# A change to a kernel

A Trainium2 kernel in Tile for eight cores. Each change is traced through the code before it is run; then its result is given, and at the end why.

## The inputs

From the reference program:

~~~python
D_MODEL = 1024
BATCH = 1
SEQ = 512
DEPTH = 2
HEAD_DIM = 64
ROPE_THETA = 10000.0
NORM_EPS = 1e-6
PLE_DIM = 256
BLOCK = 128
A_HEADS = 8
IDX_HEADS = 8
IDX_DIM = 64
TOPK_MAX = 256
B_HEADS = 8
B_KV_HEADS = 2
B_WINDOW = 128
C_HEADS = 8
C_PATTERNS = ((128, 1), (512, 4), (2048, 16))
D_HEADS = 4
D_QK_DIM = 64
D_V_DIM = 128
A_WIDTH = A_HEADS * HEAD_DIM
B_WIDTH = B_HEADS * HEAD_DIM
C_WIDTH = C_HEADS * HEAD_DIM
D_WIDTH = D_HEADS * D_V_DIM
EVEN_SPLITS = (A_WIDTH, HEAD_DIM, HEAD_DIM, IDX_HEADS * IDX_DIM, IDX_DIM, IDX_HEADS, A_WIDTH,
               B_WIDTH, B_KV_HEADS * HEAD_DIM, B_KV_HEADS * HEAD_DIM, B_WIDTH)
ODD_SPLITS = (C_WIDTH, C_WIDTH, C_WIDTH, C_WIDTH,
              D_HEADS * 2 * D_QK_DIM, D_HEADS * 2 * D_QK_DIM, D_WIDTH, D_WIDTH)
kernel_name = 'hybrid_dsa_swa_dilated_diff_trunk'
~~~

The reference program's inputs, by name, type and shape, before any split over the cores:

~~~text
x: bfloat16 [1, 512, 1024]
p: bfloat16 [2, 1, 512, 256]
norm_gain: bfloat16 [2, 1024]
w_in_even: bfloat16 [1, 1024, 3016]
w_out_even: bfloat16 [1, 1024, 1024]
a_q_gain: bfloat16 [1, 64]
a_k_gain: bfloat16 [1, 64]
idx_k_gain: bfloat16 [1, 64]
b_q_gain: bfloat16 [1, 64]
b_k_gain: bfloat16 [1, 64]
b_sinks: bfloat16 [1, 8]
w_in_odd: bfloat16 [1, 1024, 4096]
w_out_odd: bfloat16 [1, 1024, 1024]
c_q_gain: bfloat16 [1, 64]
c_k_gain: bfloat16 [1, 64]
d_q_gain: bfloat16 [1, 64]
d_k_gain: bfloat16 [1, 64]
d_lambda_q1: bfloat16 [1, 64]
d_lambda_k1: bfloat16 [1, 64]
d_lambda_q2: bfloat16 [1, 64]
d_lambda_k2: bfloat16 [1, 64]
d_subln_gain: bfloat16 [1, 128]
ple_norm_gain: bfloat16 [2, 1024]
w_ple_gate: bfloat16 [2, 1024, 1024]
w_ple_proj: bfloat16 [2, 256, 1024]
~~~

## The kernel

This version passes the check below.

~~~python
import math
import numpy as np
import concourse.bass as bass
from concourse import mybir
NCORE = 8
SEQ = 512
TOK = 64
EPS = 1e-6
NEG = -1e30
NIT = 9
LAMBDA_INIT = 0.8 - 0.6 * math.exp(-0.3)
AX = ("core_a", "core_b", "hbm")
def input_shard_spec():
    return {"x": (None, AX, None), "p": (None, None, AX, None)}
def _rope_tables():
    half = 32
    inv = 10000.0 ** (-np.arange(half, dtype=np.float64) / half)
    ang = np.arange(SEQ, dtype=np.float64)[:, None] * inv[None]
    c, s = np.cos(ang), np.sin(ang)
    return (
        np.concatenate([c, c], 1).astype(np.float32),
        np.concatenate([-s, s], 1).astype(np.float32),
    )
def _core_tables():
    cos, sin = _rope_tables()
    small = np.zeros((NCORE, 128, 133), np.float32)
    big = np.zeros((NCORE, 128, 512 + 192), np.float32)
    keys = np.arange(SEQ)
    for r in range(NCORE):
        tok = r * TOK + np.arange(128) % TOK
        small[r, :, 0:64] = cos[tok]
        small[r, :, 64:128] = sin[tok]
        small[r, :, 128] = 1.0 - (r % 2)
        small[r, :, 129] = r % 2
        small[r, :, 130] = 1 + np.arange(128) // 64
        small[r, :, 131] = 3 + np.arange(128) // 64
        big[r, :, 0:512] = np.where(keys[None] <= tok[:, None], 0.0, -4.0)
        kpos = r * TOK - 128 + np.arange(192)
        d = tok[:, None] - kpos[None]
        ok = (d >= 0) & (d < 128) & (kpos[None] >= 0)
        big[r, :, 512:704] = np.where(ok, 0.0, NEG)
    return small, big
def _shared_tables():
    cos, sin = _rope_tables()
    bias = np.zeros((128, 1024), np.float32)
    q = np.arange(128)
    for pos in range(4):
        diff = 3 - pos
        d = diff * 128 + q[:, None] - q[None, :]
        cnt = (
            ((d >= 0) & (d <= 128)).astype(int)
            + ((d >= 0) & (d % 4 == 0)).astype(int)
            + ((d >= 0) & (d % 16 == 0)).astype(int)
        )
        bias[:, pos * 128 : (pos + 1) * 128] = np.where(
            cnt > 0, 8.0 * np.log(np.maximum(cnt, 1)), NEG
        )
        bias[:, 512 + pos * 128 : 512 + (pos + 1) * 128] = np.where(d >= 0, 0.0, NEG)
    rope = np.zeros((128, 2, 4, 64), np.float32)
    for t in range(4):
        rope[:, 0, t] = cos[t * 128 : (t + 1) * 128]
        rope[:, 1, t] = sin[t * 128 : (t + 1) * 128]
    return bias, rope.reshape(128, 512)
def kernel(tc, ins, outs):
    nc = tc.nc
    F32, BF, H = mybir.dt.float32, mybir.dt.bfloat16, mybir.dt.float16
    ACT = mybir.ActivationFunctionType
    OP = mybir.AluOpType
    X = mybir.AxisListType.X
    V, S, G, T = nc.vector, nc.scalar, nc.gpsimd, nc.tensor
    groups = [list(range(NCORE))]
    pid_sp = nc.sync.partition_id()
    pid_v = nc.vector.partition_id()
    small_np, big_np = _core_tables()
    bias_np, rope_np = _shared_tables()
    small_d = nc.inline_tensor(small_np.reshape(NCORE * 128, 133), name="c_small")
    big_d = nc.inline_tensor(big_np.reshape(NCORE * 128, 704), name="c_big")
    bias_d = nc.inline_tensor(bias_np, name="c_bias")
    rope_d = nc.inline_tensor(rope_np, name="c_rope")
    fold_np = np.equal.outer(np.arange(128) % 64, np.arange(128) % 64).astype(np.float32)
    ident_np = np.eye(128, dtype=np.float32)
    misc_d = nc.inline_tensor(
        np.concatenate([ident_np, fold_np, np.ones((128, 128), np.float32)], 1), name="c_misc"
    )
    from contextlib import ExitStack
    es = ExitStack()
    with es:
        cp = es.enter_context(tc.sbuf_pool(name="const", bufs=1))
        wp = es.enter_context(tc.sbuf_pool(name="work", bufs=2))
        pz = es.enter_context(tc.psum_pool(name="pz", bufs=2))
        ps = es.enter_context(tc.psum_pool(name="ps", bufs=2))
        pt = es.enter_context(tc.psum_pool(name="pt", bufs=2))
        po = es.enter_context(tc.psum_pool(name="po", bufs=2))
        def ct(shape, dt, name, tag=None):
            return cp.tile(shape, dt, name=name, tag=tag or name)
        S.preload_act_table_set("natural_log_exp_and_others")
        xt = ct([128, 1024], BF, "xt")
        xv = ins["x"][0]
        nc.sync.dma_start(out=xt[0:64, :], in_=xv)
        misc = ct([128, 384], F32, "misc")
        nc.scalar.dma_start(out=misc[:], in_=misc_d[:])
        gains = ct([32, 128], BF, "gains")
        nc.scalar.dma_start(out=gains[0:16, :], in_=ins["norm_gain"].rearrange("d (c p) -> (d c) p", p=128))
        nc.scalar.dma_start(out=gains[16:32, :], in_=ins["ple_norm_gain"].rearrange("d (c p) -> (d c) p", p=128))
        nc.sync.dma_start(out=xt[64:128, :], in_=xv)
        g6 = ct([128, 11, 64], BF, "g6")
        def gload(eng, lst):
            for i, nm in lst:
                eng.dma_start(out=g6[:, i, :], in_=ins[nm][0].partition_broadcast(128))
        gload(nc.scalar, [(1, "a_k_gain"), (2, "idx_k_gain"), (4, "b_k_gain")])
        we = ins["w_in_even"][0].rearrange("(c p) n -> p c n", p=128)
        gate_src = [None]
        def wload(ap, n, name, tag=None):
            t = ct([128, ap.shape[1], n], BF, name, tag)
            if gate_src[0] is not None:
                G.tensor_copy(t[0:1, 0, 0:1], gate_src[0])
            nc.sync.dma_start(out=t[:], in_=ap)
            return t
        wkv = wload(we[:, :, 512:640], 128, "wkv")
        wik = wload(we[:, :, 1152:1224], 72, "wik")
        w2 = wload(we[:, :, 2248:2504], 256, "w2")
        small = ct([128, 133], F32, "small")
        nc.sync.dma_start(out=small[:], in_=small_d[bass.ds(pid_sp * 128, 128), :])
        wiq = wload(we[:, :, 640:1152], 512, "wiq")
        big = ct([128, 704], F32, "big")
        nc.sync.dma_start(out=big[:], in_=big_d[bass.ds(pid_sp * 128, 128), :])
        gload(nc.sync, [(0, "a_q_gain"), (3, "b_q_gain")])
        wbq = wload(we[:, :, 1736:2248], 512, "wbq")
        sink = ct([128, 8], BF, "sink")
        lamv = ct([128, 4, 64], BF, "lamv")
        subg = ct([128, 1], BF, "subg")
        pin = ct([64, 2, 256], BF, "pin")
        nc.sync.dma_start(out=sink[:], in_=ins["b_sinks"][0].partition_broadcast(128))
        waq = wload(we[:, :, 0:512], 512, "waq")
        wgt = ct([128, 8, 2, 512], BF, "wgt")
        wgate = [None, None]
        wproj = [None, None]
        wod = ins["w_in_odd"][0].rearrange("(c p) n -> p c n", p=128)
        w5 = ct([128, 8, 448], BF, "w5")
        bias1 = ct([128, 1024], F32, "bias1")
        rope1 = ct([128, 2, 4, 64], F32, "rope1")
        later = {}
        def gate_loads(i):
            wgate[i] = wload(ins["w_ple_gate"][i].rearrange("(c p) n -> p c n", p=128), 1024, f"wg{i}", ("wg0", "woe")[i])
            wproj[i] = wload(ins["w_ple_proj"][i].rearrange("(c p) n -> p c n", p=128), 1024, f"wp{i}", ("wp0", "w2")[i])
        def loads_b(src):
            gate_src[0] = src
            G.tensor_copy(wgt[0:1, 0, 0, 0:1], src)
            nc.sync.dma_start(out=wgt[:, :, 1, :], in_=we[:, :, 2504:3016])
            nc.sync.dma_start(out=wgt[:, :, 0, :], in_=we[:, :, 1224:1736])
            gate_src[0] = None
            later["woe"] = wload(ins["w_out_even"][0].rearrange("(c p) n -> p c n", p=128), 1024, "woe")
            nc.sync.dma_start(out=pin[:], in_=ins["p"].rearrange("d b t n -> t (d b) n"))
            gate_loads(0)
            gload(nc.sync, [(5, "c_q_gain"), (6, "d_q_gain"), (7, "c_k_gain"), (8, "d_k_gain")])
            for i, nm in enumerate(["d_lambda_q1", "d_lambda_k1", "d_lambda_q2", "d_lambda_k2"]):
                nc.sync.dma_start(out=lamv[:, i, :], in_=ins[nm][0].partition_broadcast(128))
            nc.sync.dma_start(out=subg[:], in_=ins["d_subln_gain"][0].unsqueeze(1))
            for i, off in enumerate([0, 2048, 512, 2560, 1024]):
                nc.sync.dma_start(out=w5[:, :, i * 64 : i * 64 + 64], in_=wod[:, :, bass.ds(pid_sp * 64 + off, 64)])
            nc.sync.dma_start(out=w5[:, :, 320:448], in_=wod[:, :, bass.ds((pid_sp // 2) * 128 + 3072, 128)])
            nc.sync.dma_start(out=rope1[:].rearrange("p a t d -> p (a t d)"), in_=rope_d[:])
            nc.sync.dma_start(out=bias1[:], in_=bias_d[:])
        def loads_c():
            later["wcg"] = wload(wod[:, :, 1536:2048], 512, "wcg", "waq")
            later["wdg"] = wload(wod[:, :, 3584:4096], 512, "wdg", "wbq")
            later["woo"] = wload(ins["w_out_odd"][0].rearrange("(c p) n -> p c n", p=128), 1024, "woo", "wgt")
            gate_loads(1)
        identb = ct([128, 128], BF, "identb")
        identh = ct([128, 128], H, "identh")
        onesb = ct([128, 128], BF, "onesb")
        V.tensor_copy(identb[:], misc[:, 0:128])
        S.copy(identh[:], misc[:, 0:128])
        V.tensor_copy(onesb[:], misc[:, 256:384])
        fold = misc[:, 128:256]
        foldb = ct([128, 128], BF, "foldb")
        V.tensor_copy(foldb[:], fold)
        epsc = ct([128, 1], F32, "epsc")
        G.memset(epsc[:], EPS)
        def rsqrt(out, v, scale=1.0, bias=None, newton=False):
            ln = wp.tile(list(out.shape), F32, name="ln", tag="ln%d" % out.shape[1])
            S.activation(ln[:], v, ACT.Ln, scale=scale, bias=0.0 if bias is None else bias)
            S.activation(out, ln[:], ACT.Exp, scale=-0.5)
            if newton:
                V.scalar_tensor_tensor(ln[:], out, -0.5, out, OP.mult, OP.mult)
                V.tensor_tensor(ln[:], ln[:], v, OP.mult)
                V.scalar_tensor_tensor(out, ln[:], 1.5, out, OP.add, OP.mult)
        ones32 = misc[:, 256:384]
        ptx = pt.tile([128, 8, 64], BF, name="ptx", tag="pt")
        for c in range(8):
            T.transpose(ptx[:, c, :], xt[0:64, c * 128 : (c + 1) * 128], identb[0:64, 0:64])
        ptg = pt.tile([128, 32], BF, name="ptg", tag="pt")
        T.transpose(ptg[:], gains[:], identb[0:32, 0:32])
        gT = ct([128, 4, 8], F32, "gT")
        V.tensor_copy(gT[:].rearrange("p a c -> p (a c)"), ptg[:])
        xT = ct([128, 8, 64], F32, "xT")
        S.copy(xT[:], ptx[:])
        xg = wp.tile([128, 8, 64], F32, name="xg", tag="f512", bufs=1)
        V.tensor_tensor(xg[:], ptx[:], gT[:, 0, :].unsqueeze(2).to_broadcast([128, 8, 64]), OP.mult)
        hhi = ct([128, 8, 64], H, "hhi")
        hlo = ct([128, 8, 64], H, "hlo")
        S.copy(hhi[:], xg[:])
        V.tensor_tensor(hlo[:], xg[:], hhi[:], OP.subtract)
        sqj = wp.tile([128, 1024], BF, name="sqj", tag="P")
        ssx = ct([128, 1], F32, "ssx")
        S.activation(sqj[:], xt[:], ACT.Square, accum_out=ssx[:])
        ms = ct([128, 1], F32, "ms")
        V.tensor_scalar(ms[:], ssx[:], 1.0 / 1024, EPS, OP.mult, OP.add)
        ep = ct([128, 1], F32, "ep")
        V.tensor_scalar(ep[:], ms[:], EPS, None, OP.mult)
        rx = ct([128, 1], F32, "rx")
        rsqrt(rx[:], ms[:], newton=True)
        cosr = small[:, 0:64]
        sinr = small[:, 64:128]
        kg = ct([128, 2, 64], F32, "kg")
        G.tensor_copy(kg[0:64, 0, :], g6[0:64, 1, :])
        G.tensor_copy(kg[64:128, 0, :], g6[64:128, 2, :])
        G.tensor_copy(kg[:, 1, :], g6[:, 4, :])
        def tab2(gtile):
            return lambda sl: gtile[:, sl]
        tk = ct([128, 2, 64], F32, "tkc"), ct([128, 2, 64], F32, "tks")
        for s in range(2):
            G.tensor_tensor(tk[0][:, s, :], cosr, kg[:, s, :], OP.mult)
            G.tensor_tensor(tk[1][:, s, 0:32], sinr[:, 0:32], kg[:, s, 32:64], OP.mult)
            G.tensor_tensor(tk[1][:, s, 32:64], sinr[:, 32:64], kg[:, s, 0:32], OP.mult)
        def bc(ap, n):
            return ap.unsqueeze(1).to_broadcast([ap.shape[0], n, ap.shape[1]])
        def norm_rope_hl(z, nh, cg, sg, norm, name, mode, E):
            if norm:
                sq = wp.tile([128, nh, 64], F32, name="sq", tag="sq")
                S.activation(sq[:], z, ACT.Square)
            t1 = wp.tile([128, nh, 64], F32, name="t1", tag="t1")
            t2 = wp.tile([128, nh, 64], F32, name="t2", tag="t2")
            E.tensor_tensor(t1[:], z, cg, OP.mult)
            E.tensor_tensor(t2[:, :, 0:32], z[:, :, 32:64], sg[:, :, 0:32], OP.mult)
            E.tensor_tensor(t2[:, :, 32:64], z[:, :, 0:32], sg[:, :, 32:64], OP.mult)
            E.tensor_tensor(t1[:], t1[:], t2[:], OP.add)
            if norm:
                ss = wp.tile([128, nh], F32, name="ss", tag="ss")
                V.tensor_reduce(ss[:], sq[:], X, OP.add)
                rs = wp.tile([128, nh], F32, name="rs", tag="rs")
                V.tensor_scalar(ss[:], ss[:], 1.0 / 64, ep[:], OP.mult, OP.add)
                rsqrt(rs[:], ss[:], newton=True)
                yield
                E.tensor_tensor(t1[:], t1[:], rs[:].unsqueeze(2).to_broadcast([128, nh, 64]), OP.mult)
            w = 192 if mode == "q" else 128
            o = wp.tile([128, nh, w], H, name=name, tag="qhl")
            S.copy(o[:, :, 0:64], t1[:])
            if mode == "q":
                S.copy(o[:, :, 128:192], t1[:])
            E.tensor_tensor(o[:, :, 64:128], t1[:], o[:, :, 0:64], OP.subtract)
            return o
        def drain(g):
            try:
                while True:
                    next(g)
            except StopIteration as e:
                return e.value
        hl = (hhi, hlo)
        def proj(out_fn, rhs_fn):
            for c in range(8):
                for i in range(2):
                    for hf in range(2):
                        T.matmul(
                            out_fn(hf),
                            lhsT=hl[i][:, c, :],
                            rhs=rhs_fn(hf, c),
                            start=(c == 0 and i == 0),
                            stop=(c == 7 and i == 1),
                        )
        zk = pz.tile([128, 512], F32, name="zk", tag="z")
        proj(lambda hf: zk[hf * 64 : hf * 64 + 64, 0:64], lambda hf, c: (wik if hf else wkv)[:, c, 0:64])
        proj(
            lambda hf: zk[hf * 64 : hf * 64 + 64, 128:132],
            lambda hf, c: wik[:, c, 64:72].rearrange("p (j e) -> p e j", e=2)[:, hf],
        )
        proj(lambda hf: zk[hf * 64 : hf * 64 + 64, 64:128], lambda hf, c: w2[:, c, 64 * hf : 64 * hf + 64])
        iw = ct([128, 4], F32, "iw")
        V.tensor_copy(iw[:], zk[:, 128:132])
        kq = drain(norm_rope_hl(zk[:, 0:128].rearrange("p (s d) -> p s d", d=64), 2, tk[0][:], tk[1][:], True, "kq", "k", V))
        ptk = pt.tile([128, 2, 128], H, name="ptk", tag="pt")
        for s in range(2):
            T.transpose(ptk[:, s, :], kq[:, s, :], identh[:])
        kTo = ct([128, 256], H, "kTo")
        V.tensor_copy(kTo[:], ptk[:].rearrange("p s t -> p (s t)"))
        kTa = ct([128, 10, 4, 64], H, "kTa")
        G.memset(kTa[:, 0:2], 0.0)
        kdst = kTa[:, 2:10].rearrange("p r a t -> p r (a t)")
        with tc.collective(replica_groups=groups, shared_outs=[kdst], sems=1) as cc:
            (recv,) = cc.sems
            inc = cc.remote_dma_broadcast_einops(kdst, kTo[:], remote_sem=recv, repeat="R p f -> S p R f")
            cc.wait_inc(recv, 16, acquire=[kdst])
        zv = pz.tile([128, 512], F32, name="zv", tag="z")
        for off, n, w, wo in ((0, 64, wkv, 64), (64, 128, w2, 128)):
            for c in range(8):
                T.matmul(zv[0:64, off : off + n], lhsT=hhi[:, c, :], rhs=w[:, c, wo : wo + n], start=(c == 0), stop=(c == 7))
        vo = ct([64, 192], H, "vo")
        V.tensor_scalar(vo[:], zv[0:64, 0:192], rx[0:64, :], None, OP.mult)
        va = ct([128, 4, 64], H, "va")
        vb = ct([64, 10, 128], H, "vb")
        G.memset(vb[:, 0:2], 0.0)
        with tc.collective(replica_groups=groups, shared_outs=[va[:], vb[:, 2:10]], sems=2) as cc:
            r1, r2 = cc.sems
            cc.remote_dma_broadcast_einops(va[:], vo[:, 0:64], remote_sem=r1, repeat="R (j i) f -> S (R i) j f", sizes={"j": 4, "i": 16})
            cc.remote_dma_broadcast_einops(vb[:, 2:10], vo[:, 64:192], remote_sem=r2, repeat="R p f -> S p R f")
            cc.wait_inc(r1, 16, acquire=[va[:]])
            cc.wait_inc(r2, 16, acquire=[vb[:, 2:10]])
        taq = ct([128, 64], F32, "taqc"), ct([128, 64], F32, "taqs")
        tbq = ct([128, 64], F32, "tbqc"), ct([128, 64], F32, "tbqs")
        for tb, gi in ((taq, 0), (tbq, 3)):
            G.tensor_tensor(tb[0][:], cosr, g6[:, gi, :], OP.mult)
            G.tensor_tensor(tb[1][:, 0:32], sinr[:, 0:32], g6[:, gi, 32:64], OP.mult)
            G.tensor_tensor(tb[1][:, 32:64], sinr[:, 32:64], g6[:, gi, 0:32], OP.mult)
        def qproj(w, off, name):
            z = pz.tile([128, 512], F32, name="z" + name, tag="z")
            proj(
                lambda hf: z[hf * 64 : hf * 64 + 64, 0:256],
                lambda hf, c: w[:, c, off : off + 512].rearrange("p (j e d) -> p e j d", e=2, d=64)[:, hf],
            )
            return z[:, 0:256].rearrange("p (s d) -> p s d", d=64)
        def q_to_sbuf(z, name):
            zs_ = ct([128, 4, 64], F32, "zsb" + name)
            S.copy(zs_[:], z)
            return zs_[:]
        def qtrans(q, name):
            qT = ct([128, 2, 4, 128], H, name + "T")
            for f in range(2):
                tp = pt.tile([128, 4, 128], H, name="tpq", tag="pt")
                for j in range(4):
                    T.transpose(tp[:, j, :], q[:, j, f * 64 : f * 64 + 128], identh[:])
                (S.copy if f else V.tensor_copy)(qT[:, f], tp[:])
            return qT
        ziq = qproj(wiq, 0, "iq")
        zbq = qproj(wbq, 0, "bq")
        iqh = drain(norm_rope_hl(ziq, 4, bc(cosr, 4), bc(sinr, 4), False, "iq", "q", V))
        iqT = qtrans(iqh, "iq")
        loads_b(va[0:1, 0, 0:1])
        ikA = kTa[:, 2:10, 1, :]
        akA = kTa[:, 2:10, 0, :]
        acc = ct([128, 512], F32, "acc")
        for j in range(4):
            sc = ps.tile([128, 512], F32, name="sc", tag="s")
            for f in range(2):
                T.matmul(sc[:], lhsT=iqT[:, f, j, :], rhs=ikA, start=(f == 0), stop=(f == 1))
            rl = wp.tile([128, 512], F32, name="rl", tag="sm")
            S.activation(rl[:], sc[:], ACT.Relu)
            if j == 0:
                V.tensor_scalar(acc[:], rl[:], iw[:, 0:1], None, OP.mult)
            else:
                V.scalar_tensor_tensor(acc[:], rl[:], iw[:, j : j + 1], acc[:], OP.mult, OP.add)
        bqs = q_to_sbuf(zbq, "b")
        scf = ps.tile([128, 512], F32, name="scf", tag="s")
        T.matmul(scf[:], lhsT=fold, rhs=acc[:], start=True, stop=True)
        zaq = qproj(waq, 0, "aq")
        aqs = q_to_sbuf(zaq, "a")
        bm = ct([128, 1], F32, "bm")
        V.tensor_reduce(bm[:], scf[:], X, OP.max, apply_absolute_value=True)
        V.tensor_scalar(bm[:], bm[:], 1.0001, 1e-30, OP.mult, OP.add)
        V.reciprocal(bm[:], bm[:])
        zs = ct([128, 512], F32, "zs")
        V.scalar_tensor_tensor(zs[:], scf[:], bm[:], big[:, 0:512], OP.mult, OP.add)
        def sigmoid(out, z, scale=1.0):
            V.tensor_scalar(z, z, -40.0 / scale, None, OP.max)
            S.activation(out, z, ACT.Exp, scale=-scale)
            S.activation(out, out, ACT.Ln, bias=1.0)
            S.activation(out, out, ACT.Exp, scale=-1.0)
        def silu(zp, name, scale_bc=None):
            zz = wp.tile(list(zp.shape), F32, name="zz", tag="zz")
            if scale_bc is not None:
                V.tensor_tensor(zz[:], zp, scale_bc, OP.mult)
            else:
                V.tensor_copy(zz[:], zp)
            sg = ct(list(zp.shape), F32, name, {"sgc": "mlo", "sgd": "mhi"}.get(name))
            zc = wp.tile(list(zp.shape), F32, name="zc", tag="zc")
            G.tensor_copy(zc[:], zz[:])
            sigmoid(sg[:], zc[:])
            G.tensor_tensor(sg[:], sg[:], zz[:], OP.mult)
            return sg
        def gateT(w, name):
            zg = po.tile([128, 4, 64], F32, name="zg", tag="o")
            for j in range(4):
                for c in range(8):
                    T.matmul(zg[:, j, :], lhsT=w[:, c, j * 128 : (j + 1) * 128], rhs=hhi[:, c, :], start=(c == 0), stop=(c == 7))
            return silu(zg[:], name, res["rxb"][:].unsqueeze(1).to_broadcast([128, 4, 64]))
        def softmax_rows(sp, bias, n, init, perm=None):
            sm = wp.tile([128, n], F32, name="sm", tag="sm")
            m = wp.tile([128, 1], F32, name="m", tag="m")
            V.tensor_tensor_reduce(sm[:], sp, bias, 0.125, init, OP.add, OP.max, m[:])
            nm = wp.tile([128, 1], F32, name="nm", tag="nm")
            V.tensor_scalar(nm[:], m[:], -1.0, None, OP.mult)
            P = wp.tile([128, n], H, name="P", tag="P")
            den = wp.tile([128, 1], F32, name="den", tag="den")
            S.activation(P[:] if perm is None else P[:].rearrange(perm[1], **perm[2]), sm[:] if perm is None else sm[:].rearrange(perm[0], **perm[2]), ACT.Exp, bias=nm[:], accum_out=den[:])
            return P, den, nm
        def scale_rows(P, den):
            ri = wp.tile([128, 1], F32, name="ri", tag="ri")
            V.reciprocal(ri[:], den[:])
            V.tensor_scalar(P[:], P[:], ri[:], None, OP.mult)
        yT = ct([128, 8, 64], H, "yT")
        res = {}
        def side_work():
            rdiag = ct([64, 64], F32, "rdiag")
            V.tensor_scalar(rdiag[:], misc[0:64, 0:64], rx[0:64, :], None, OP.mult)
            gb = norm_rope_hl(bqs, 4, bc(tbq[0][:], 4), bc(tbq[1][:], 4), True, "bq", "q", G)
            next(gb)
            sinkf = ct([128, 4], F32, "sinkf")
            for hf in range(2):
                G.tensor_copy(
                    sinkf[hf * 64 : hf * 64 + 64, :],
                    sink[hf * 64 : hf * 64 + 64, :].rearrange("p (j e) -> p e j", e=2)[:, hf],
                )
            kw = ct([128, 3, 2, 64], H, "kw")
            V.tensor_copy(kw[:], kTa[:, bass.ds(pid_v, 3), 2:4, :])
            vw = ct([64, 3, 128], H, "vw")
            V.tensor_copy(vw[:], vb[:, bass.ds(pid_v, 3), :])
            yield
            bqh = drain(gb)
            prx = po.tile([128, 64], F32, name="prx", tag="o")
            T.matmul(prx[:], lhsT=ones32[0:64, :], rhs=rdiag[:], start=True, stop=True)
            rxb = ct([128, 64], F32, "rxb")
            res["rxb"] = rxb
            V.tensor_copy(rxb[:], prx[:])
            yield
            bqT = qtrans(bqh, "bq")
            ga = norm_rope_hl(aqs, 4, bc(taq[0][:], 4), bc(taq[1][:], 4), True, "aq", "q", G)
            next(ga)
            yield
            aqh = drain(ga)
            sgb = gateT(wgt[:, :, 1], "sgb")
            yield
            res["sga"] = gateT(wgt[:, :, 0], "sga")
            oB = po.tile([128, 4, 64], F32, name="oB", tag="o")
            def b_scores(j):
                sc = ps.tile([128, 512], F32, name="scb", tag="s")
                for f in range(2):
                    T.matmul(sc[:, 0:192], lhsT=bqT[:, f, j, :], rhs=kw[:, :, j // 2, :], start=(f == 0), stop=(f == 1))
                P, den, nm = softmax_rows(sc[:, 0:192], big[:, 512:704], 192, sinkf[:, j : j + 1])
                es_ = wp.tile([128, 1], F32, name="es_", tag="es_")
                S.activation(es_[:], sinkf[:, j : j + 1], ACT.Exp, bias=nm[:])
                return P, den, es_
            def b_scale(P, den, es_):
                V.tensor_tensor(den[:], den[:], es_[:], OP.add)
                scale_rows(P, den)
            def b_out(j, P):
                tp = pt.tile([64, 3, 128], H, name="tpb", tag="pt")
                for s in range(3):
                    T.transpose(tp[:, s, :], P[:, s * 64 : s * 64 + 64], identh[:])
                PT = wp.tile([64, 3, 128], H, name="PTb", tag="PTb")
                (S.copy if j % 2 else V.tensor_copy)(PT[:], tp[:])
                return PT
            def b_pv(j, PT):
                for hf in range(2):
                    for s in range(3):
                        T.matmul(
                            oB[hf * 64 : hf * 64 + 64, j, :],
                            lhsT=vw[:, s, (j // 2) * 64 : (j // 2) * 64 + 64],
                            rhs=PT[:, s, hf * 64 : hf * 64 + 64],
                            start=(s == 0),
                            stop=(s == 2),
                        )
            yield
            prev = None
            aqT = None
            for j in range(4):
                cur = b_scores(j)
                if prev is not None:
                    b_pv(*prev)
                yield
                b_scale(*cur)
                if j == 0:
                    res["aqT"] = qtrans(aqh, "aq")
                yield
                prev = (j, b_out(j, cur[0]))
                yield
            b_pv(*prev)
            yield
            V.tensor_tensor(yT[:, 4:8, :], sgb[:], oB[:], OP.mult)
        side = side_work()
        def fill():
            try:
                next(side)
            except StopIteration:
                pass
        ktab = small[:, 130:133]
        junk = ct([128, 512], BF, "junk")
        junk2 = ct([128, 512], BF, "junk2", "fin2")
        w = 2.0
        md = wp.tile([128, 3], F32, name="md", tag="md")
        V.tensor_scalar(md[:], ktab, w / 5, -1.0, OP.mult, OP.add)
        for k in range(NIT):
            cd = wp.tile([128, 1], F32, name="cd", tag="cd")
            ca = wp.tile([128, 1], F32, name="ca", tag="ca")
            u0 = wp.tile([128, 1], BF, name="u0", tag="u0")
            u1 = wp.tile([128, 1], BF, name="u1", tag="u1")
            S.activation(junk2[:], zs[:], ACT.Sign, scale=-1.0, bias=md[:, 1:2], accum_out=ca[:])
            V.tensor_scalar(junk[:], zs[:], md[:, 0:1], 0.0, OP.is_lt, OP.add, accum_out=cd[:])
            V.tensor_scalar(u0[:], cd[:], 384.5, None, OP.is_le)
            V.tensor_scalar(u1[:], ca[:], 256.0, None, OP.is_le)
            fs = pz.tile([128, 1], F32, name="fs", tag="z")
            T.matmul(fs[:], lhsT=foldb[:], rhs=u0[:], start=True, stop=False)
            T.matmul(fs[:], lhsT=foldb[:], rhs=u1[:], start=False, stop=True)
            bs = wp.tile([128, 3], F32, name="bs", tag="bs")
            V.scalar_tensor_tensor(bs[:], ktab, -4.0 * w / 25, md[:], OP.mult, OP.add)
            fill()
            md = wp.tile([128, 3], F32, name="md", tag="md")
            V.scalar_tensor_tensor(md[:], fs[:].to_broadcast([128, 3]), w / 5, bs[:], OP.mult, OP.add)
            w = w / 5
        lo = ct([128, 1], F32, "lo")
        hi = ct([128, 1], F32, "hi")
        V.tensor_scalar(lo[:], md[:, 2:3], -5e-7, None, OP.add)
        V.tensor_scalar(hi[:], md[:, 2:3], w + 5e-7, None, OP.add)
        mlo = ct([128, 512], BF, "mlo")
        mhi = ct([128, 512], BF, "mhi")
        need = ct([128, 1], F32, "need")
        V.tensor_scalar(mhi[:], zs[:], hi[:], 0.0, OP.is_gt, OP.add, accum_out=need[:])
        V.tensor_scalar(mlo[:], zs[:], lo[:], None, OP.is_ge)
        V.tensor_scalar(need[:], need[:], -1.0, 128.0, OP.mult, OP.add)
        pre = ct([128, 512], F32, "pre", "acc")
        V.tensor_tensor_scan(pre[:], mlo[:], mhi[:], 0.0, OP.add, OP.subtract)
        selb = ct([128, 512], BF, "selb", "junk")
        V.scalar_tensor_tensor(selb[:], pre[:], need[:], mlo[:], OP.is_le, OP.mult)
        V.tensor_tensor(selb[:], selb[:], mhi[:], OP.max)
        abias = ct([128, 512], F32, "abias", "zs")
        V.tensor_scalar(abias[:], selb[:], -1.0, -NEG, OP.add, OP.mult)
        while "aqT" not in res:
            fill()
        aqT = res["aqT"]
        oA = po.tile([128, 4, 64], F32, name="oA", tag="o")
        for j in range(4):
            sc = ps.tile([128, 512], F32, name="sca", tag="s")
            for f in range(2):
                T.matmul(sc[:], lhsT=aqT[:, f, j, :], rhs=akA, start=(f == 0), stop=(f == 1))
            P, den, nm = softmax_rows(sc[:], abias[:], 512, -3e38, perm=("p (r j i) -> p j r i", "p (j r i) -> p j r i", dict(r=8, j=4)))
            scale_rows(P, den)
            tp = pt.tile([128, 4, 128], H, name="tpa", tag="pt")
            for s in range(4):
                T.transpose(tp[:, s, :], P[:, s * 128 : s * 128 + 128], identh[:])
            PT = wp.tile([128, 4, 128], H, name="PT", tag="PT")
            S.copy(PT[:], tp[:])
            for hf in range(2):
                for s in range(4):
                    T.matmul(
                        oA[hf * 64 : hf * 64 + 64, j, :],
                        lhsT=va[:, s, :],
                        rhs=PT[:, s, hf * 64 : hf * 64 + 64],
                        start=(s == 0),
                        stop=(s == 3),
                    )
        for _ in range(40):
            fill()
        V.tensor_tensor(yT[:, 0:4, :], res["sga"][:], oA[:], OP.mult)
        loads_c()
        ptp = pt.tile([128, 4, 64], BF, name="ptp", tag="pt")
        for d in range(2):
            for c in range(2):
                T.transpose(ptp[:, d * 2 + c, :], pin[:, d, c * 128 : (c + 1) * 128], identb[0:64, 0:64])
        pT = ct([128, 4, 64], BF, "pT")
        V.tensor_copy(pT[:], ptp[:])
        def colsum_rstd(src, name):
            sq = wp.tile([128, 8, 64], BF, name="sqb", tag="sqb", bufs=1)
            S.activation(sq[:], src, ACT.Square)
            pss = ps.tile([128, 64], F32, name="pss", tag="s")
            for c in range(8):
                T.matmul(pss[:], lhsT=onesb[:], rhs=sq[:, c, :], start=(c == 0), stop=(c == 7))
            r = ct([128, 64], F32, name)
            rsqrt(r[:], pss[:], scale=1.0 / 1024, bias=epsc[:])
            return r
        def mm8(w, rhs, nk):
            o = po.tile([128, 8, 64], F32, name="mm8", tag="o")
            for n in range(8):
                for kc in range(nk):
                    T.matmul(o[:, n, :], lhsT=w[:, kc, n * 128 : (n + 1) * 128], rhs=rhs(kc), start=(kc == 0), stop=(kc == nk - 1))
            return o
        def post(i, xin, yt, wo, name):
            o = mm8(wo, lambda kc: yt[:, kc, :], 8)
            x1 = ct([128, 8, 64], F32, name + "x1", "zs")
            V.tensor_tensor(x1[:], o[:], xin, OP.add)
            hg = ct([128, 8, 64], H, name + "hg", "hg")
            V.scalar_tensor_tensor(hg[:], x1[:], 1.0 / 32, gT[:, 2 + i, :].unsqueeze(2).to_broadcast([128, 8, 64]), OP.mult, OP.mult)
            r = colsum_rstd(x1[:], name + "r")
            zg = mm8(wgate[i], lambda kc: hg[:, kc, :], 8)
            zr = wp.tile([128, 8, 64], F32, name="zr", tag="zr", bufs=1)
            V.tensor_tensor(zr[:], zg[:], r[:].unsqueeze(1).to_broadcast([128, 8, 64]), OP.mult)
            th = wp.tile([128, 8, 64], F32, name="thp", tag="thp", bufs=1)
            sigmoid(th[:], zr[:], 32.0)
            pp = mm8(wproj[i], lambda kc: pT[:, i * 2 + kc, :], 2)
            V.tensor_tensor(th[:], th[:], pp[:], OP.mult)
            x2 = ct([128, 8, 64], F32, name + "x2", ("l0x2", "aqT")[i])
            V.tensor_tensor(x2[:], th[:], x1[:], OP.add)
            return x2
        x2 = post(0, xT[:], yT, later["woe"], "l0")
        r1 = colsum_rstd(x2[:], "r1")
        xg1 = wp.tile([128, 8, 64], F32, name="xg1", tag="f512", bufs=1)
        V.tensor_tensor(xg1[:], x2[:], gT[:, 1, :].unsqueeze(2).to_broadcast([128, 8, 64]), OP.mult)
        h1 = ct([128, 8, 64], H, "h1")
        V.tensor_tensor(h1[:], xg1[:], r1[:].unsqueeze(1).to_broadcast([128, 8, 64]), OP.mult)
        hA = ct([128, 8, 512], H, "hA", "wiq")
        hdst = hA[:].rearrange("p c (r t) -> p c r t", r=8)
        with tc.collective(replica_groups=groups, shared_outs=[hdst], sems=1) as cc:
            (recv,) = cc.sems
            cc.remote_dma_broadcast_einops(hdst, h1[:], remote_sem=recv, repeat="R p c t -> S p c R t")
            cc.wait_inc(recv, 16, acquire=[hdst])
        def gate1(w, name):
            zg = po.tile([128, 4, 64], F32, name="zg1", tag="o")
            for j in range(4):
                for c in range(8):
                    T.matmul(zg[:, j, :], lhsT=w[:, c, j * 128 : (j + 1) * 128], rhs=h1[:, c, :], start=(c == 0), stop=(c == 7))
            return silu(zg[:], name)
        sgc = gate1(later["wcg"], "sgc")
        sgd = gate1(later["wdg"], "sgd")
        lj = wp.tile([128, 64], F32, name="lj", tag="lj", bufs=1)
        ls = ct([128, 2], F32, "ls")
        for i in range(2):
            V.tensor_tensor_reduce(lj[:], lamv[:, 2 * i, :], lamv[:, 2 * i + 1, :], 1.0, 0.0, OP.mult, OP.add, ls[:, i : i + 1])
        le = ct([128, 2], F32, "le")
        S.activation(le[:], ls[:], ACT.Exp)
        nlam = ct([128, 1], F32, "nlam")
        V.scalar_tensor_tensor(nlam[:], le[:, 1:2], -LAMBDA_INIT, le[:, 0:1], OP.add, OP.subtract)
        sub1 = ct([128, 1], F32, "sub1")
        V.tensor_scalar(sub1[:], subg[:], 1.0 - LAMBDA_INIT, None, OP.mult)
        t1c = ct([128, 4, 4, 64], F32, "t1c")
        t1s = ct([128, 4, 4, 64], F32, "t1s")
        for kd in range(4):
            gg = g6[:, 5 + kd, :]
            G.tensor_tensor(t1c[:, :, kd, :], rope1[:, 0], bc(gg, 4), OP.mult)
            G.tensor_tensor(t1s[:, :, kd, 0:32], rope1[:, 1, :, 0:32], bc(gg[:, 32:64], 4), OP.mult)
            G.tensor_tensor(t1s[:, :, kd, 32:64], rope1[:, 1, :, 32:64], bc(gg[:, 0:32], 4), OP.mult)
        qT1 = ct([128, 4, 128], H, "qT1", "zsbb")
        kT1 = ct([128, 4, 128], H, "kT1", "zsba")
        vc = ct([128, 4, 128], H, "vc", "sgb")
        vd = ct([128, 4, 128], H, "vd", "sga")
        for t in range(4):
            z = pz.tile([128, 512], F32, name="z1", tag="z")
            for c in range(8):
                T.matmul(z[:, 0:448], lhsT=hA[:, c, t * 128 : t * 128 + 128], rhs=w5[:, c, :], start=(c == 0), stop=(c == 7))
            zq = z[:, 0:256].rearrange("p (s d) -> p s d", d=64)
            sq = wp.tile([128, 4, 64], F32, name="sq", tag="sq")
            S.activation(sq[:], zq, ACT.Square)
            ss = wp.tile([128, 4], F32, name="ss", tag="ss")
            V.tensor_reduce(ss[:], sq[:], X, OP.add)
            rs = wp.tile([128, 4], F32, name="rs", tag="rs")
            rsqrt(rs[:], ss[:], scale=1.0 / 64, bias=epsc[:])
            t1 = wp.tile([128, 4, 64], F32, name="t1", tag="t1")
            t2 = wp.tile([128, 4, 64], F32, name="t2", tag="t2")
            V.tensor_tensor(t1[:], zq, t1c[:, t], OP.mult)
            V.tensor_tensor(t2[:, :, 0:32], zq[:, :, 32:64], t1s[:, t, :, 0:32], OP.mult)
            V.tensor_tensor(t2[:, :, 32:64], zq[:, :, 0:32], t1s[:, t, :, 32:64], OP.mult)
            G.tensor_tensor(t1[:], t1[:], t2[:], OP.add)
            qk = wp.tile([128, 4, 64], H, name="qk", tag="qk")
            V.tensor_tensor(qk[:], t1[:], rs[:].unsqueeze(2).to_broadcast([128, 4, 64]), OP.mult)
            S.activation(vc[:, t, 0:64], z[:, 256:320], ACT.Copy, scale=small[:, 128:129])
            S.activation(vc[:, t, 64:128], z[:, 256:320], ACT.Copy, scale=small[:, 129:130])
            S.copy(vd[:, t, :], z[:, 320:448])
            tp = pt.tile([128, 2, 128], H, name="tp1", tag="pt")
            for s in range(2):
                T.transpose(tp[:, s, :], qk[:, 2 * s : 2 * s + 2, :].rearrange("p a d -> p (a d)"), identh[:])
            V.tensor_copy(qT1[:, t, :], tp[:, 0, :])
            S.copy(kT1[:, t, :], tp[:, 1, :])
        a2 = ct([128, 8, 2, 64], H, "a2", "iqT")
        for t in range(4):
            n = (t + 1) * 128
            for hd in range(2):
                sc = ps.tile([128, 512], F32, name="sc1", tag="s")
                T.matmul(
                    sc[:, 0:n],
                    lhsT=qT1[hd * 64 : hd * 64 + 64, t, :],
                    rhs=kT1[hd * 64 : hd * 64 + 64, 0 : t + 1, :],
                    start=True,
                    stop=True,
                )
                b0 = hd * 512 + 512 - n
                P, den, nm = softmax_rows(sc[:, 0:n], bias1[:, b0 : b0 + n], n, -3e38)
                scale_rows(P, den)
                tp = pt.tile([128, 4, 128], H, name="tpp", tag="pt")
                for s in range(t + 1):
                    T.transpose(tp[:, s, :], P[:, s * 128 : (s + 1) * 128], identh[:])
                PT = wp.tile([128, 4, 128], H, name="PT1", tag="PT")
                (S.copy if hd else V.tensor_copy)(PT[:, 0 : t + 1, :], tp[:, 0 : t + 1, :])
                o = po.tile([128, 128], F32, name="o1", tag="o")
                vt = vd if hd else vc
                for s in range(t + 1):
                    T.matmul(o[:], lhsT=vt[:, s, :], rhs=PT[:, s, :], start=(s == 0), stop=(s == t))
                V.tensor_copy(a2[:, 2 * t : 2 * t + 2, hd, :], o[:].rearrange("p (r t) -> p r t", t=64))
        a2r = ct([128, 8, 2, 64], H, "a2r", "bqT")
        a2i = a2[:].rearrange("p s a t -> p s (a t)")
        a2o = a2r[:].rearrange("p s a t -> p s (a t)")
        with tc.collective(replica_groups=groups, shared_outs=[a2o], sems=1) as cc:
            (recv,) = cc.sems
            cc.remote_dma_broadcast_einops(a2o, a2i, remote_sem=recv, rearrange="R p S f -> S p R f")
            cc.wait_inc(recv, 16, acquire=[a2o])
        y1 = ct([128, 8, 64], H, "y1", "yT")
        rc = a2r[:].rearrange("p (j e) a t -> p e a j t", e=2)
        oc = wp.tile([128, 4, 64], F32, name="oc", tag="oc", bufs=1)
        V.tensor_tensor(oc[:], rc[:, 0, 0], rc[:, 1, 0], OP.add)
        V.tensor_tensor(y1[:, 0:4, :], oc[:], sgc[:], OP.mult)
        od = wp.tile([128, 4, 64], F32, name="od", tag="od", bufs=1)
        V.scalar_tensor_tensor(od[:], rc[:, 1, 1], nlam[:], rc[:, 0, 1], OP.mult, OP.add)
        sqd = wp.tile([128, 4, 64], BF, name="sqd", tag="sqd", bufs=1)
        S.activation(sqd[:], od[:], ACT.Square)
        pd = ps.tile([128, 256], F32, name="pd", tag="s")
        T.matmul(pd[:], lhsT=onesb[:], rhs=sqd[:].rearrange("p h t -> p (h t)"), start=True, stop=True)
        rd = wp.tile([128, 256], F32, name="rd", tag="rd", bufs=1)
        rsqrt(rd[:], pd[:], scale=1.0 / 128, bias=epsc[:])
        V.tensor_tensor(od[:], od[:], sgd[:], OP.mult)
        V.scalar_tensor_tensor(y1[:, 4:8, :], od[:], sub1[:], rd[:].rearrange("p (h t) -> p h t", t=64), OP.mult, OP.mult)
        x4 = post(1, x2[:], y1, later["woo"], "l1")
        x4b = ct([128, 8, 64], BF, "x4b", "h1")
        V.tensor_copy(x4b[:], x4[:])
        pf = pt.tile([64, 1024], BF, name="pf", tag="pt")
        for c in range(8):
            T.transpose(pf[:, c * 128 : (c + 1) * 128], x4b[:, c, :], identb[:])
        of = ct([64, 1024], BF, "of", "xt")
        V.tensor_copy(of[:, 0:512], pf[:, 0:512])
        S.copy(of[:, 512:1024], pf[:, 512:1024])
        fin = ct([64, 8, 1024], BF, "fin", "wg0")
        with tc.collective(replica_groups=groups, shared_outs=[fin[:]], sems=1) as cc:
            (recv,) = cc.sems
            cc.remote_dma_broadcast_einops(fin[:], of[:], remote_sem=recv, repeat="R p f -> S p R f")
            cc.wait_inc(recv, 16, acquire=[fin[:]])
        nc.sync.dma_start(out=outs[0][0].rearrange("(r p) n -> p r n", p=64), in_=fin[:])
~~~

## The check

Each version is built for the chip and then run in the instruction-level simulator with its race detector on. The run must end, and the outputs must be finite and agree with the reference within bounds. A version can fail by a data race, a semaphore race, a deadlock, NaN or inf, wrong values, a read of memory that it has not written, or a refusal by the build. The simulator fills memory that was never written with NaN and refuses most reads of bytes that still belong to an earlier tile. Tile gives a tile its slot at its first write; tiles of one tag take their slots in the order in which the code first writes them, while other ready work may be reordered; a deadlock over slots is found when the kernel is built. The race detector takes semaphore waits and drains, with what follows from them, as order. Queue order serves between TensorE's matmuls and transposes, except in the row-tile case below; on another engine it does not order a compute instruction's write after an earlier compute instruction's read, whatever the distance. It also counts as data races, when nothing orders them, two engines on one PSUM bank and 32-partition quadrant, reads included; two matmuls from different row tiles of one tiling mode into one bank and quadrant; and two Pool instructions in which different Q7 cores both read or both write the same 16 partitions, the cores being counted from each operand's start partition. A wait on an engine's compute instruction covers its earlier compute instructions. Most reads of SBUF or PSUM bytes last written under another tensor's name are refused, padding included.

## Change 1, to the kernel above

~~~diff
--- before.py
+++ after.py
@@ -145,10 +145,15 @@
             wproj[i] = wload(ins["w_ple_proj"][i].rearrange("(c p) n -> p c n", p=128), 1024, f"wp{i}", ("wp0", "w2")[i])
         def loads_b(src):
             gate_src[0] = src
-            G.tensor_copy(wgt[0:1, 0, 0, 0:1], src)
+            for t in (wgt[0:1, 0, 0, 0:1], wgt[0:1, 0, 1, 0:1], pin[0:1, 0, 0:1], rope1[0:1, 0, 0, 0:1], bias1[0:1, 0:1]):
+                G.tensor_copy(t, src)
+            for i in range(6):
+                G.tensor_copy(w5[0:1, 0, i * 64 : i * 64 + 1], src)
+            for i in range(5, 9):
+                G.tensor_copy(g6[0:1, i, 0:1], src)
+            G.tensor_copy(lamv[0:1, :, 0:1], src.unsqueeze(1).to_broadcast([1, 4, 1]))
             nc.sync.dma_start(out=wgt[:, :, 1, :], in_=we[:, :, 2504:3016])
             nc.sync.dma_start(out=wgt[:, :, 0, :], in_=we[:, :, 1224:1736])
-            gate_src[0] = None
             later["woe"] = wload(ins["w_out_even"][0].rearrange("(c p) n -> p c n", p=128), 1024, "woe")
             nc.sync.dma_start(out=pin[:], in_=ins["p"].rearrange("d b t n -> t (d b) n"))
             gate_loads(0)
@@ -526,17 +531,17 @@
             fill()
         aqT = res["aqT"]
         oA = po.tile([128, 4, 64], F32, name="oA", tag="o")
-        for j in range(4):
+        def a_front(j):
             sc = ps.tile([128, 512], F32, name="sca", tag="s")
             for f in range(2):
                 T.matmul(sc[:], lhsT=aqT[:, f, j, :], rhs=akA, start=(f == 0), stop=(f == 1))
-            P, den, nm = softmax_rows(sc[:], abias[:], 512, -3e38, perm=("p (r j i) -> p j r i", "p (j r i) -> p j r i", dict(r=8, j=4)))
-            scale_rows(P, den)
+            return softmax_rows(sc[:], abias[:], 512, -3e38, perm=("p (r j i) -> p j r i", "p (j r i) -> p j r i", dict(r=8, j=4)))
+        def a_tr(P):
             tp = pt.tile([128, 4, 128], H, name="tpa", tag="pt")
             for s in range(4):
                 T.transpose(tp[:, s, :], P[:, s * 128 : s * 128 + 128], identh[:])
-            PT = wp.tile([128, 4, 128], H, name="PT", tag="PT")
-            S.copy(PT[:], tp[:])
+            return tp
+        def a_pv(j, PT):
             for hf in range(2):
                 for s in range(4):
                     T.matmul(
@@ -546,6 +551,17 @@
                         start=(s == 0),
                         stop=(s == 3),
                     )
+        with tc.manual_schedule(engines={mybir.EngineType.DVE, mybir.EngineType.Activation, mybir.EngineType.PE}):
+            fr = {0: a_front(0), 1: a_front(1)}
+            for j in range(4):
+                P, den, nm = fr.pop(j)
+                scale_rows(P, den)
+                tp = a_tr(P)
+                if j + 2 < 4:
+                    fr[j + 2] = a_front(j + 2)
+                PT = wp.tile([128, 4, 128], H, name="PT", tag="PT")
+                (V.tensor_copy if j % 2 else S.copy)(PT[:], tp[:])
+                a_pv(j, PT)
         for _ in range(40):
             fill()
         V.tensor_tensor(yT[:, 0:4, :], res["sga"][:], oA[:], OP.mult)
~~~

### Trace

1. Hunks, in order.
 - Hunk 1, in `loads_b`: one-element Pool copies of `src` = `va[0:1, 0, 0:1]` go into `wgt` (both halves), `pin`, `rope1`, `bias1`, `w5` (six columns), `g6` (rows 5..8) and `lamv` (four elements). `gate_src[0] = None` goes, so every later `wload` also begins with a Pool copy: woe, wg0, wp0, then wcg, wdg, woo, wg1, wp1.
 - Hunk 2: the A loop is split into `a_front` (tags "s", "sm", "m", "nm", "P", "den"), `a_tr` (tag "pt") and `a_pv` (bank of `oA`).
 - Hunk 3: a `manual_schedule` over DVE, Activation and PE runs two fronts ahead, calls front j+2 between `a_tr(P)` and the PT copy of trip j, and sends the odd PT copies to VectorE.

2. Hunk 1, shapes and bytes. `src` is [1,1] in H. The targets `wgt[0:1, 0, 1, 0:1]`, `pin[0:1, 0, 0:1]`, `rope1[0:1, 0, 0, 0:1]`, `bias1[0:1, 0:1]` and `w5[0:1, 0, i*64:i*64+1]` are all [1,1] in SBUF. The `lamv` copy has target [1,4,1] and source [1,1,1] broadcast to [1,4,1]. A dtype-changing copy on GpSimd in SBUF breaks no rule.
 Does every seeded byte get real data later? `w5` columns 0,64,...,256 fall in the five 64-wide DMAs and column 320 in the last one. `g6` 5..8, `lamv` 0..3, `pin`, `rope1`, `bias1` and both `wgt` halves are each written whole by a DMA. The seed never survives.

3. Hunk 1, order. Who writes `va` before the copies read it? The collective does, and `cc.wait_inc(r1, 16, acquire=[va[:]])` precedes the call of `loads_b`. No later line writes `va`, so the reads in `loads_c` also hold. The seed and the DMA over it are a write after a write on one tile, which Tile tracks.
 Do the Pool copies touch 16 partitions through two cores? Each starts at partition 0, so core 0 serves them. Other Pool operands that include partition 0 start there too. Closed by the `[0:1, ...]` starts.

4. Hunk 1, slots. In `loads_c`, `wg1` has tag "woe", whose earlier tile is read only later, by `mm8(wo, ...)` in `post(0)`. Its first write is now a Pool copy that waits for that release. Does `post(0)` need Pool work behind it? `post`, `colsum_rstd` and `sigmoid` use V, S and T only. `woo` waits for `wgt`, read last in `gateT(wgt[:, :, 0], "sga")`; wcg and wdg wait for `waq` and `wbq`, read earlier. No circle here.

5. Hunk 2: what is still alive when the block begins? `wp` has `bufs=2`, so tag "P" has two slots, and `softmax_rows` in side work draws on the same tag. The bisection calls `fill()` once in each of `NIT = 9` trips. Counting the yields of `side_work`:
 - 1 after `vw`; 2 after `rxb`; 3 after `next(ga)`; 4 after `sgb`; 5 after the helper definitions.
 - 6 after `b_scores(0)`; 7 after `b_scale` and `res["aqT"] = qtrans(...)`; 8 after `b_out(0)`.
 - 9 after `cur = b_scores(1)` and `b_pv(*prev)`.
 `while "aqT" not in res` then adds no fill. So b_scores(1) has written its P, called Pb1 here, while its `b_scale` and `b_out` are traced only by `for _ in range(40): fill()` after the block. Pb1 holds one "P" slot, and its den holds one "den" slot.

6. The old loop under this state: P of A0 takes the other slot, is scaled and transposed, and frees it before A1's P is written. One free slot was enough.

7. New order per engine, with PA0..PA3 the A tiles:
 - PE: sc0, sc1, tr0, sc2, pv0, tr1, sc3, pv1, ...
 - DVE: ttr0, nm0, ttr1, nm1, scale0, ttr2, nm2, scale1, ttr3, nm3, PT1 copy, ...
 - ACT: exp0, exp1, exp2, PT0 copy, exp3, ...

8. "P" slots by hand. Pb1 in slot a, PA0 in slot b (exp0). exp1 writes PA1 and needs a slot: does that already stop? PA0 is released by tr0, which needs sc1, scale0 and exp0; scale0 stands behind ttr1 and nm1, and these need sc1 and an "sm" slot, not exp1. So tr0 runs, slot b is freed, and exp1 puts PA1 there.
 exp2 writes PA2. Slot a holds Pb1 and slot b holds PA1.
 - PA1 is released after tr1. tr1 stands behind pv0 on PE. pv0 reads PT0. PT0 is written by `S.copy`, which stands behind exp2 on ACT.
 - So exp2 waits for tr1, tr1 for pv0, pv0 for the PT0 copy, and that copy for exp2.
 The circle closes at j = 0 unless Pb1 leaves slot a first.

9. Can Pb1 be released early by moving side work forward? Its last reads are the transposes in `b_out(1)`, into `tpb`, tag "pt". In code order the tiles of "pt" are first written as tpa0, tpa1, tpa2, tpa3 and only then tpb of j = 1. tpa1 is first written by tr1, which is inside the circle. Even if DVE and PE instructions from outside the block could pass it, tpb1 cannot precede tpa1. That exit is shut. Within the block, the three engines named are kept in written order by `manual_schedule`, whose body is not printed; the name and its engine list are taken at their word.

10. The other tags of the block.
 - "den": den of b1 stays in one slot; den0 is freed by the reciprocal of scale0, den1 by that of scale1. scale1 needs exp1 and stands behind ttr2 and nm2, neither of which needs exp2. No circle.
 - "sm", "m", "nm": those of b1 are read within `b_scores`, so two slots serve the fronts.
 - "s": sc2 needs sc0 released by ttr0. Closed by DVE order.
 - "pt": tp0 and tp1 fit in two slots; "PT": PT0 and PT1 likewise.
 - Banks: sca, tpa and oA belong to different PSUM pools and hence lie in different banks. `V.tensor_copy` of tp into SBUF in H is legal for VectorE; its only PSUM input is tp.

11. Weighing. The Pool seeds of hunk 1 are legal and ordered, and all are overwritten. The block is arithmetically the old one, so neither wrong values nor NaN is to be expected. The fault is the two-deep prefetch over a two-slot "P" tag while Pb1 still occupies one slot: exp2 can get no slot, and the PT0 copy stands behind it on ACT. It does not depend on timing, since the trace order fixes the nine fills and the "pt" order blocks the escape. The forecast is a slot deadlock, found when the kernel is built.

Verdict before the run: it deadlocks (chance of passing: 5 in 100).

### Result

The version deadlocked.

~~~text
concourse.bass_interp.DeadlockException: Deadlock detected!
Tile wg1_1164 (needed by I-1165, InstTensorCopy from kernel.py::116) is waiting for a slot of tag 'woe' of pool 'const' (bufs=1); all of that tag's slots are held by woe_491.
Tile P_1000 (needed by I-1002, InstActivation from kernel.py::398) is waiting for a slot of tag 'P' (without tag= or offset=, a tile's tag is its name) of pool 'work' (bufs=2); all of that tag's slots are held by P_929, P_981.
If the tiles on a line above must be live at the same time, raise bufs= for their tag or give some of them another tag.
Core 0, ins I-1004, InstTensorCopy from kernel.py::563 deadlocked waiting for instruction I-1002, InstActivation from kernel.py::398 to start in instruction I-1004
Core 0, ins I-1005, InstMatmult from kernel.py::547 deadlocked waiting for instruction I-1004, InstTensorCopy from kernel.py::563 to complete in instruction I-1005
Core 0, ins I-1006, InstMatmult from kernel.py::547 deadlocked waiting for instruction I-1004, InstTensorCopy from kernel.py::563 to complete in instruction I-1006
Core 0, ins I-1006, InstMatmult from kernel.py::547 deadlocked waiting for instruction I-1005, InstMatmult from kernel.py::547 to start in instruction I-1006
Core 0, ins I-1007, InstMatmult from kernel.py::547 deadlocked waiting for instruction I-1006, InstMatmult from kernel.py::547 to start in instruction I-1007
Core 0, ins I-1009, InstMatmult from kernel.py::547 deadlocked waiting for instruction I-100
~~~

## Trying a fix

Step 8 found it: P_1000 is PA2, wanted by exp2 (I-1002); P_929 is Pb1 and P_981 is PA1, and I-1004 is the PT0 copy. The wg1_1164 line is downstream, since woe_491 awaits `post(0)`. A third "P" slot preserves both fronts ahead; `sqj` shares the tag.

~~~diff
--- before.py
+++ after.py
@@ -207,5 +207,5 @@
         S.copy(hhi[:], xg[:])
         V.tensor_tensor(hlo[:], xg[:], hhi[:], OP.subtract)
-        sqj = wp.tile([128, 1024], BF, name="sqj", tag="P")
+        sqj = wp.tile([128, 1024], BF, name="sqj", tag="P", bufs=3)
         ssx = ct([128, 1], F32, "ssx")
         S.activation(sqj[:], xt[:], ACT.Square, accum_out=ssx[:])
@@ -394,5 +394,5 @@
             nm = wp.tile([128, 1], F32, name="nm", tag="nm")
             V.tensor_scalar(nm[:], m[:], -1.0, None, OP.mult)
-            P = wp.tile([128, n], H, name="P", tag="P")
+            P = wp.tile([128, n], H, name="P", tag="P", bufs=3)
             den = wp.tile([128, 1], F32, name="den", tag="den")
             S.activation(P[:] if perm is None else P[:].rearrange(perm[1], **perm[2]), sm[:] if perm is None else sm[:].rearrange(perm[0], **perm[2]), ACT.Exp, bias=nm[:], accum_out=den[:])
~~~

With Pb1 in one slot, exp2 takes the slot that tr0 frees, so the PT0 copy, pv0 and tr1 can follow; exp3 then needs only tr1. The two "den" slots suffice, because scale1 and scale2 do not wait for exp2 and exp3 respectively. The cost is one slot of 2 KiB per partition, and a rough count of the tiles leaves room. The remaining risk is a fault in the unrun block or the later Pool seeds. Chance of passing: 77 in 100.

The patched version passed the check.

The run confirms that a third "P" slot cures the deadlock, that the space suffices and that all three hunks pass together; the version was not run on a chip. "exp3 then needs only tr1" is too narrow: `tr1` frees its "P" slot, but exp3 also needs `nm3` and the "den" slot freed by scale2. The patch gives up one slot of SBUF. Calling `a_front(j + 2)` after the PT copy is another place, untested.

## Why change 1 failed

The rule is that a tile can be first written only when one of its tag's `bufs` slots is free; it comes from the message and the description of the check. Before the change, each A tile was transposed before the next front was written, so one free slot of tag 'P' was enough beside the suspended B tile.

On a chip. The build stops while the instructions are being ordered, so no program exists and nothing reaches a chip.

On a chip. The build stops while the instructions are being ordered, so no program exists and nothing reaches a chip.

The trace in hindsight. The forecast was right, by the true cause. Steps 5 and 8 decided it, and they hold: the first counts the fills and the second closes the circle that the message confirms. Step 9 rested on the unseen body of `manual_schedule` and on the "pt" order; the deadlock settles that the B tile did not get out early. Step 4 found no circle on "woe", and the message's line on that tag fits a wait downstream of the stall. The message names no fault in the hunk 1 seeds; the patched version, which keeps them, passed.

To carry over. When a loop is software-pipelined over tagged tiles, count the live tiles of each tag at block entry, including those of a suspended generator, then check whether the next front's first write stands on an engine queue ahead of work that frees a slot.
